# A change to a kernel

A Trainium2 kernel in raw Bass. Each change is traced through the code before it is run; then its result is given, and at the end why.

## The inputs

From the reference program:

~~~python
D_MODEL = 1024
BATCH = 1
SEQ = 256
DEPTH = 2
ROPE_THETA = 500000.0
NORM_EPS = 1e-6
LN_EPS = 1e-5
Q_BLOCK = 128
N_EVEN = (DEPTH + 1) // 2
N_ODD = DEPTH // 2
A_WIDTH = D_MODEL // 2
A_QK_DIM = 64
A_HEADS = A_WIDTH // (2 * A_QK_DIM)
A_V_DIM = 2 * A_QK_DIM
A_ROT = A_QK_DIM // 4
B_WIDTH = D_MODEL // 2
B_GROUPS = 4
B_GROUP_CH = B_WIDTH // B_GROUPS
B_CHUNK = 128
EVEN_IN = 3 * A_WIDTH + 2 * B_WIDTH
C_WIDTH = D_MODEL // 2
C_WINDOWS = (2, 4, 8, 16)
C_GROUPS = len(C_WINDOWS)
C_GROUP_CH = C_WIDTH // C_GROUPS
D_HEADS = 8
D_NOPE = 64
D_ROPE = 32
D_V = 64
D_Q_RANK = 384
D_KV_RANK = 256
D_WIDTH = D_HEADS * D_V
ODD_IN = C_WIDTH + D_Q_RANK + D_KV_RANK + D_ROPE
FFN_DENSE = 2816
N_EXPERTS = 8
TOP_K = 2
FFN_EXPERT = 3584
kernel_name = "hybrid_diffattn_sgu_pool_mla_moe"
~~~

The reference program's inputs, by name, type and shape:

~~~text
x: float32 [1, 256, 1024]
norm_mix_even: float32 [1, 1024]
w_in_even: float32 [1, 1024, 2560]
lam_q1: float32 [1, 64]
lam_k1: float32 [1, 64]
lam_q2: float32 [1, 64]
lam_k2: float32 [1, 64]
subln_g: float32 [1, 128]
sgu_ln_g: float32 [1, 512]
sgu_ln_b: float32 [1, 512]
sgu_w: float32 [1, 4, 128, 128]
sgu_b: float32 [1, 4, 128]
w_out_even: float32 [1, 1024, 1024]
norm_ffn_even: float32 [1, 1024]
ffn_wg: float32 [1, 1024, 2816]
ffn_wu: float32 [1, 1024, 2816]
ffn_wd: float32 [1, 2816, 1024]
norm_mix_odd: float32 [1, 1024]
w_in_odd: float32 [1, 1024, 1184]
pool_w: float32 [1, 4, 128, 128]
pool_scale: float32 [1, 512]
q_norm_g: float32 [1, 384]
w_uq: float32 [1, 384, 768]
kv_norm_g: float32 [1, 256]
w_ukv: float32 [1, 256, 1024]
w_out_odd: float32 [1, 1024, 1024]
norm_ffn_odd: float32 [1, 1024]
router: float32 [1, 1024, 8]
moe_wg: float32 [1, 8, 1024, 3584]
moe_wu: float32 [1, 8, 1024, 3584]
moe_wd: float32 [1, 8, 3584, 1024]
final_norm: float32 [1024]
~~~

## The kernel

This version passes the check below. Parts that the changes do not touch are left out, as marked.

~~~python
import math
from contextlib import ExitStack
import numpy as np
import concourse.bass as bass
from concourse import mybir
F32 = mybir.dt.float32
F32R = mybir.dt.float32r
I32 = mybir.dt.int32
ALU = mybir.AluOpType
ACT = mybir.ActivationFunctionType
AX = mybir.AxisListType
P = 128
D = 1024
S = 256
T = S // P
# ... lines 16 to 18 left out
MAPS = 8
# ... lines 20 to 25 left out
NE, FE = 8, 3584
FB = FE // 512
SLOTS = P
EXTRA = 2 * S // (SLOTS + 1)
ITEMS = NE + EXTRA
NEG = -1e30
CQ, CKV = 384, 256
WINDOWS = (2, 4, 8, 16)
CONST = {}
# ... lines 35 to 40 left out
def constants():
# ... lines 42 to 48 left out
    lower8 = (np.arange(NE)[None, :] < np.arange(NE)[:, None]).astype(np.float32).reshape(-1)
    parts = dict(ident=np.eye(P), causal=np.where(i[None, :] <= i[:, None], 0.0, NEG),
                 iota=np.tile(i, (P, 1)), before=(i[:, None] < i[None, :]), ones=np.ones((P, P)),
                 ropeA=rope(2 * A_HALF), ropeD=rope(2 * D_HALF),
                 lower8=np.tile(lower8, (P, 1)), iota8=np.tile(np.arange(NE), (P, 1)))
# ... lines 54 to 64 left out
        self.src, self.shape, self.quantum = src, shape, quantum
# ... lines 66 to 70 left out
def trunk(nc, A, consts_d, bands_d, out):
    units, groups = [], {}
    def add(name, src, shape, quantum):
# ... lines 74 to 76 left out
    def add_out(name, w):
        rows = w[512 * (name == "oe"):512 * (name == "oe") + 512, :].rearrange("(c p) n -> p c n", p=P)
        parts = 1 if name == "oe" else 2
# ... lines 80 to 90 left out
    def add_down(f):
        w = widths[f]
        rows = A["ffn_wd"][0][512 * f:512 * f + w, :].rearrange("(c p) n -> p c n", p=P)
# ... lines 94 to 146 left out
    with ExitStack() as ctx:
        def sbuf(name, shape, dt=F32, on=ctx):
            return on.enter_context(nc.sbuf_tensor(name, [P] + list(shape), dt))
        def sem(name):
            return ctx.enter_context(nc.semaphore(name))
# ... lines 152 to 157 left out
        slot_of = sbuf("slot_of", [T, ITEMS + 1])
        gate_of = sbuf("gate_of", [T, ITEMS])
        active = ctx.enter_context(nc.sbuf_tensor("active", [1, ITEMS + 1], I32))
        expert = ctx.enter_context(nc.sbuf_tensor("expert", [1, ITEMS], I32))
        xn = sbuf("xn", [T, D])
# ... lines 163 to 173 left out
        row_f = sbuf("row_f", [T, 2])
        row_of = ctx.enter_context(nc.sbuf_tensor("row_of", [P, T, 2], I32))
        gate_kept = sbuf("gate_kept", [T, 2])
# ... lines 177 to 208 left out
        pool_s = sbuf("pool_s", [4], on=odd)
        c_hi = sbuf("c_hi", [5, S], F32R, on=odd)
        c_lo = sbuf("c_lo", [5, S], F32R, on=odd)
# ... lines 212 to 230 stand in the diff
        hT_hi = sbuf("hT_hi", [2, 4, P], F32R)
        hT_lo = sbuf("hT_lo", [2, 4, P], F32R)
        y_lo = sbuf("y_lo", [D], F32R)
        pick = sbuf("pick", [T, SLOTS])
        pickT = sbuf("pickT", [S], F32R)
        ring_b = sbuf("ring_b", [RING2 - RING1, 4096])
# ... lines 237 to 242 stand in the diff
        pooledT = qf[:, :, :, :].rearrange("p t m d -> p (t m d)")[:, 0:4 * S].rearrange("p (g s) -> p g s", g=4)
        qf_junk = qf[:, :, :, :].rearrange("p t m d -> p t (m d)")
        ps = ctx.enter_context(nc.psum_tensor("ps", [P, 8, 512], F32))
        flat = ps[:, :, :].rearrange("p b n -> p (b n)")
        xs = nc.dram_tensor("xs", (ITEMS + 1, P, D), F32, kind="Internal").ap()
        def st(name, k=0, n=None):
            at, w = dict(SSQ=(0, 8), MS=(8, 8), ROOT=(16, 8), NEGMAX=(24, 8), ESUM=(32, 8), MAX=(40, 8), EINV=(48, 8),
                         SUM=(56, 2), NEGMU=(58, 2), VSQ=(60, 2), LDOT=(62, 2), LEXP=(64, 2), NLAM=(66, 1), TMP=(67, 1),
                         JUNK=(68, 1), MARK=(69, 1), LEFT=(70, 1), NEGMAX1=(72, 8), ESUM1=(80, 8),
                         EINV1=(88, 8), RSTD=(96, 2), LNBIAS=(98, 2), RSTDQK=(100, 4),
                         SUBC=(104, 1), TABLE=(105, 1))[name]
            return stats[:, at + k:at + k + (w if n is None else n)]
        def con(name):
            a, b = CONST[name]
            return table[:, a:b]
        ident = con("ident")
        def slot(s):
            return ring_a[:, s] if s < RING1 else ring_b[:, s - RING1]
        ident_in, const_in, x_in, lead_gain_in, grow_in, gain_in, even_in, bands_in, odd_in, rw_in = map(sem, (
            "ident_in", "const_in", "x_in", "lead_gain_in", "grow_in", "gain_in", "even_in", "bands_in", "odd_in", "rw_in"))
        loaded = [sem(f"loaded{s}") for s in range(RING2)]
        first_in = [sem(f"first_in{k}") for k in range(units[0].quanta - 1)]
        hi_done, lo_done, q_used = sem("hi_done"), sem("lo_done"), sem("q_used")
        t_ready = [sem("t_ready0"), sem("t_ready1")]
        t_free = [sem("t_free0"), sem("t_free1")]
        t_head, evacuated, kv_first = map(sem, ("t_head", "evacuated", "kv_first"))
        lead_gain_turned, lead_gain_done, gains_turned, gains_done = map(sem, (
            "lead_gain_turned", "lead_gain_done", "gains_turned", "gains_done"))
        ssq_done, ms_done, root_done, rstd_done = map(sem, ("ssq_done", "ms_done", "root_done", "rstd_done"))
        dve_chain = sem("dve_chain")
        lam_dot, lam_exp, roped = sem("lam_dot"), sem("lam_exp"), sem("roped")
        mu_done, vsq_done, ln_ready, ln_step, ln_applied = map(sem, (
            "mu_done", "vsq_done", "ln_ready", "ln_step", "ln_applied"))
        sgu_masked, ob_done, oa_done, od_done = map(sem, ("sgu_masked", "ob_done", "oa_done", "od_done"))
        scored, sc_read, negmax, exped, combined, o_ready = map(sem, (
            "scored", "sc_read", "negmax", "exped", "combined", "o_ready"))
        diag_done, row_done, fgate = sem("diag_done"), sem("row_done"), sem("fgate")
        fsilu, fmul, f_head, f_done, down_added = map(sem, ("fsilu", "fmul", "f_head", "f_done", "down_added"))
        kpe_done = sem("kpe_done")
        h_done = sem("h_done")
        logits_done, top_done, top_exp, sel_done, routed = map(sem, (
# ... lines 284 to 289 stand in the diff
        picked, gathered, pickT_ready, pickT_done, xg_head, xg_rest = map(sem, (
            "picked", "gathered", "pickT_ready", "pickT_done", "xg_head", "xg_rest"))
        silu_done, mul_done, hT_ready, hT_head, hT_rest = map(sem, (
            "silu_done", "mul_done", "hT_ready", "hT_head", "hT_rest"))
        y_head, y_rest, scattered, added, last_added = map(sem, (
            "y_head", "y_rest", "scattered", "added", "last_added"))
        y_half, scale_ready, out_ready, out_ready1, stored = map(sem, (
# ... lines 297 to 306 left out
        def _(sp):
# ... lines 308 to 311 left out
            per = lead.shape[0] // lead.quanta
            for k in range(lead.quanta):
                sp.dma_start(slot(0)[:, k * lead.quantum:(k + 1) * lead.quantum].rearrange("p (c n) -> p c n", c=per),
                             lead.src[:, per * k:per * (k + 1)]).then_inc(
                                 first_in[k] if k < lead.quanta - 1 else loaded[0], 16)
            sp.dma_start(table[:, P:CONSTS], consts_d[:, P:CONSTS]).then_inc(const_in, 16)
            for u, unit in enumerate(units):
# ... lines 319 to 323 left out
                sp.dma_start(slot(u % RING1)[:, 0:unit.size].rearrange("p (c n) -> p c n", c=unit.shape[0]),
                             unit.src).then_inc(loaded[u % RING1], 16)
# ... lines 326 to 344 left out
            def load_tokens(n):
                sp.wait_ge(xs_in, 16 * 2 * T)
                sp.wait_ge(gathered, 2 * n)
                sp.dma_start(xg_rows[:, :], xs[n]).then_inc(xg_loaded, 16)
            def keep_rows(n):
                sp.wait_ge(y_out, 2 * n + 3)
                sp.dma_start(xs[n], y_kept).then_inc(y_stored, 16)
# ... lines 352 to 366 left out
            sp.wait_ge(routed, 1)
# ... lines 368 to 374 left out
            for t in range(T):
                sp.wait_ge((out_ready, out_ready1)[t], 1)
                sp.dma_start(out[0].rearrange("(t p) d -> p t d", p=P)[:, t], xn[:, t, :]).then_inc(stored, 16)
            sp.wait_ge(stored, 16 * T)
        @block.gpsimd
        def _(pool):
# ... lines 381 to 394 left out
            pool.affine_select(out=sgu_w[:, :, :], in_=sgu_w[:, :, :], compare_op=ALU.is_ge, fill=0.0, base=0,
# ... lines 396 to 398 left out
            for t in range(T):
                vg = proj[:, t, 2048:2560]
                pool.tensor_scalar(vg, vg, st("ROOT", t, 1), st("LNBIAS", t, 1), ALU.mult, ALU.add).then_inc(ln_step, 1)
# ... lines 402 to 404 left out
                pool.tensor_tensor(vg, vg, gain[:, 512:1024], ALU.add).then_inc(ln_applied, 1)
# ... lines 406 to 410 left out
            pool.dma_start(pool_w[:, :, :], A["pool_w"][0].rearrange("g c d -> c g d")).then_inc(odd_in, 16)
            with nc.allow_non_contiguous_dma("512 words, once"):
                pool.dma_start(pool_s[:, :], A["pool_scale"][0].rearrange("(g d) -> d g", d=P)).then_inc(odd_in, 16)
# ... lines 414 to 421 stand in the diff
                for n in range(2):
                    pool.indirect_dma_start(xs.rearrange("n p d -> (n p) d"),
                                            bass.IndirectOffsetOnAxis(row_of[:, t, n:n + 1], 0), tokens[:, t, :],
                                            None).then_inc(xs_in, 16)
            pool.wait_ge(xs_in, 16 * 2 * T)
            pool.wait_ge(gathered, 2)
            pool.wait_ge(y_stored, 16 * (NE - 1) + 1)
            for n in range(2):
                if n:
                    pool.wait_ge(kept_added, T)
                for t in range(T):
                    pool.indirect_dma_start(tokens[:, t, :], None, xs.rearrange("n p d -> (n p) d"),
                                            bass.IndirectOffsetOnAxis(row_of[:, t, n:n + 1], 0)).then_inc(kept_in, 16)
        @block.scalar
        def _(act):
            split = [0]
            heads_made = [0]
            copy = nc.scalar.activation
# ... lines 440 to 444 left out
            def hi_upto(n):
                while split[0] < min(n, Q1):
# ... lines 447 to 455 left out
                    copy(w_hi[:, q % NQ, 0:w], slot(u % RING1)[:, k * w:(k + 1) * w], ACT.Copy).then_inc(hi_done, 1)
                    split[0] += 1
            def norm_sums(srcs, junk):
                for c, src in enumerate(srcs):
                    copy(junk[c], src, ACT.Square, accum_out=st("SSQ", c, 1)).then_inc(ssq_done, 1)
# ... lines 461 to 465 left out
            def root(n, w, at=0):
                act.wait_ge(ms_done, n)
                copy(st("ROOT", at, w), st("MS", at, w), ACT.Sqrt).then_inc(root_done, 1)
            def head(name, f, dst, chunks=2, base=0, g=None, each=None):
                k = fills[name] + f
                act.wait_ge(*filled(k))
                src = ps[:, fbank(k), 0:256 * chunks].rearrange("p (c s) -> p c s", c=chunks)
# ... lines 473 to 485 left out
            def evac(k, dst, src):
                act.wait_ge(*filled(k))
                copy(dst, src, ACT.Copy).then_inc(t_free[k % 2], 1)
# ... lines 489 to 492 left out
            def exponentials(L, ee, qt, maps):
                act.wait_ge(negmax, 2 * L + qt + 1)
                mine, neg, total = ((e_first, "NEGMAX", "ESUM"), (ee, "NEGMAX1", "ESUM1"))[qt]
# ... lines 496 to 540 left out
            copy(st("LEXP"), st("LDOT"), ACT.Exp).then_inc(lam_exp, 1)
# ... lines 542 to 588 left out
            for f, w in enumerate(widths):
# ... lines 590 to 594 left out
                copy(x, x, ACT.Silu).then_inc(fsilu, 1)
# ... lines 596 to 599 left out
                copy(f_hi[:, f % 2, 0:c, :], x, ACT.Copy).then_inc(f_head, 1)
# ... lines 601 to 644 left out
            for t in range(T):
                act.wait_ge(*((kv_first, 1) if t == 0 else (q_used, end("ukv"))))
                src = flat[:, 2048 * (1 - t):2048 * (1 - t) + 1024].rearrange("p (m d) -> p m d", m=MAPS)
# ... lines 648 to 662 left out
            for t in range(T):
                ins = copy(proj2[:, t, 0:512], ps[:, 2 + t, :], ACT.Copy, scale=st("RSTD", t, 1))
# ... lines 665 to 670 left out
            for f in range(4):
# ... lines 672 to 675 left out
                copy(xt_hi[:, f, :], ps[:, 6 + k % 2, 0:256], ACT.Copy, scale=pool_s[:, f:f + 1]).then_inc(t_head, 1)
# ... lines 677 to 682 left out
                evac(k, eT2[:, f // 2, 4 * (f % 2):4 * (f % 2) + 4, :],
                     ps[:, 6 + k % 2, :].rearrange("p (m s) -> p m s", m=4))
            hi_upto(b + 7)
            head_tile("od", 0)
# ... lines 687 to 692 stand in the diff
            evac(fills["router"], xT[:, 0:2, :], ps[:, 6 + fills["router"] % 2, :].rearrange("p (c s) -> p c s", c=2))
            act.wait_ge(h_done, 4)
            half_sums(1, (0,))
            k = fills["router"] + 2
# ... lines 697 to 700 left out
            copy(wts[:, :, 1:2], wts[:, :, 0:1], ACT.Exp).then_inc(top_exp, 1)
            assert split[0] == Q1
            def expert_head(i, q):
                j, k = q // 4, q % 4
                if k == 0:
                    fills_before = U1 // RING1 if j % RING2 < RING1 else 0
                    act.wait_ge(loaded[j % RING2], 16 * (fills_before + UI // RING2 * i + j // RING2 + 1))
                act.wait_ge(q_used, Q1 + QI * i + q - NQ + 1)
# ... lines 709 to 718 stand in the diff
                    act.wait_ge(q_used, Q1 + QI * (i + 1))
                nc.scalar.activation(y_kept[:, 512 * half:512 * half + 512], ps[:, 4 + half, :],
                                     ACT.Copy).then_inc(y_out, 1)
            def y_heads(i):
                for half in range(2):
# ... lines 724 to 727 left out
                    nc.scalar.activation(y_hi[:, 512 * half:512 * half + 512], ps[:, 4 + half, :],
                                         ACT.Copy).then_inc(y_head, 1)
            def item_heads(i, start, by_product):
# ... lines 731 to 737 left out
                def hT_heads(f):
                    act.wait_ge(hT_ready, FB * i + f + 1)
                    nc.scalar.activation(hT_hi[:, f % 2], ps[:, 7, :].rearrange("p (c s) -> p c s", c=4),
                                         ACT.Copy).then_inc(hT_head, 1)
                for f in range(FB):
                    if f:
                        heads_ahead(("gate", f))
# ... lines 745 to 750 left out
                    if by_product and f == 3:
                        act.wait_ge(pickT_ready, i - NE + 2)
                        nc.scalar.activation(pickT[:, :], ps[:, 6, 0:S], ACT.Copy).then_inc(pickT_done, 1)
# ... lines 754 to 756 left out
                if not by_product:
                    gathered_heads(i + 1)
                if not by_product:
                    heads_upto(QI + NQ)
                    y_rows(i, 0)
                    heads_upto(QI + NQ + 1)
                    y_rows(i, 1)
# ... lines 764 to 772 stand in the diff
                item_heads(i, AHEAD, False)
            item_heads(NE - 1, AHEAD, True)
            act.wait_ge(routed, 1)
            extra_count = act.value_load(active[0:1, 0:1], min_val=0, max_val=EXTRA)
            with act.Fori(NE, ITEMS) as i:
                with act.If(extra_count + NE - i > 0):
                    y_heads(i - 1)
                    gathered_heads(i)
                    item_heads(i, 0, True)
            copy(st("TABLE"), ident[:, 0:1], ACT.Sqrt)
# ... lines 783 to 789 left out
            copy(xn[:, 1, :], xn[:, 1, :], ACT.Copy, scale=st("ROOT", 1, 1)).then_inc(out_ready1, 1)
        @block.vector
        def _(dve):
# ... lines 793 to 795 left out
            def link(ins):
                chain[0] += 1
                ins.then_inc(dve_chain, 1)
                dve.wait_ge(dve_chain, chain[0])
            def lo_upto(n):
                while split[0] < min(n, Q1):
# ... lines 802 to 805 left out
                    v.tensor_tensor(w_lo[:, q % NQ, 0:w], slot(u % RING1)[:, k * w:(k + 1) * w],
                                    w_hi[:, q % NQ, 0:w].bitcast(F32), ALU.subtract).then_inc(lo_done, 1)
# ... lines 808 to 811 left out
            def mean_eps(w, width, eps=NORM_EPS, src="SSQ"):
                v.tensor_scalar(st("MS", 0, w), st(src, 0, w), 1.0 / width, eps, ALU.mult, ALU.add).then_inc(ms_done, 1)
# ... lines 814 to 826 left out
            def rest(name, f, dst, chunks=2, base=0, g=None, each=None):
# ... lines 828 to 830 left out
                src = ps[:, fbank(k), 0:256 * chunks].rearrange("p (c s) -> p c s", c=chunks)
# ... lines 832 to 843 left out
            def rest_tile(name, t, each=None):
# ... lines 845 to 847 left out
                src = ps[:, 6 + k % 2, :].rearrange("p (c s) -> p c s", c=4)
# ... lines 849 to 855 left out
            def rope(x, tab, half, G, tmp):
                a, _ = CONST[tab]
# ... lines 858 to 870 left out
            def evac(k, dst, src):
                dve.wait_ge(*filled(k))
                v.tensor_copy(dst, src).then_inc(t_free[k % 2], 1)
# ... lines 874 to 878 left out
            def scores0(L, scale, bank):
                dve.wait_ge(scored, 3 * L + 1)
                v.scalar_tensor_tensor(out=e_first, in0=ps[:, bank:bank + 2, :].rearrange("p b (m k) -> p (b m) k", k=P),
                                       scalar=scale, in1=causal, op0=ALU.mult, op1=ALU.add).then_inc(sc_read, 1)
# ... lines 883 to 885 left out
            def scores1(L, ee, scale, bank, half):
# ... lines 887 to 890 left out
                v.scalar_tensor_tensor(out=mine[:, :, P:S], in0=sc[:, :, P:S], scalar=scale, in1=causal[:, 0:4, :],
                                       op0=ALU.mult, op1=ALU.add).then_inc(sc_read, 1)
# ... lines 893 to 897 left out
            def combine(ee, qt):
                dve.wait_ge(exped, qt + 1)
                inv, total = (("EINV", "ESUM"), ("EINV1", "ESUM1"))[qt]
# ... lines 901 to 910 left out
            def residual(half, done, banks, scale=False):
                dve.wait_ge(q_used, done)
                for t in range(T):
                    hb = h[:, t, 512 * half:512 * half + 512]
                    src = ps[:, banks[t] + half * (banks[2]), :]
# ... lines 916 to 1033 left out
            row = rrow[:, :].rearrange("p (u s) -> p u s", u=1)
            for f, w in enumerate(widths):
# ... lines 1036 to 1050 left out
                v.tensor_tensor(f_lo[:, f % 2, 0:c, :], x, f_hi[:, f % 2, 0:c, :].bitcast(F32),
                                ALU.subtract).then_inc(f_done, 1)
# ... lines 1053 to 1071 left out
            v.tensor_scalar(st("MS", 2, 2), st("SSQ", 2, 2), 1.0 / CKV, NORM_EPS, ALU.mult, ALU.add).then_inc(ms_done, 1)
# ... lines 1073 to 1076 left out
            v.tensor_copy(kf[:, :, :, D_NOPE:D_QK], kpe.to_broadcast([P, T, MAPS, 2 * D_HALF])).then_inc(kpe_done, 1)
# ... lines 1078 to 1101 left out
            for f in range(4):
# ... lines 1103 to 1105 left out
                v.scalar_tensor_tensor(out=xt_lo[:, f, :], in0=ps[:, 6 + k % 2, 0:256], scalar=pool_s[:, f:f + 1],
                                       in1=xt_hi[:, f, :].bitcast(F32), op0=ALU.mult,
                                       op1=ALU.subtract).then_inc(t_free[k % 2], 1)
# ... lines 1109 to 1130 left out
            v.tensor_tensor(rwg[:, :, :], rw[:, :, :], gcol[:, GCOLS["norm_ffn_odd"]:GCOLS["norm_ffn_odd"] + KC].rearrange(
                "p (c u) -> p c u", u=1).to_broadcast([P, KC, NE]), ALU.mult).then_inc(rwg_done, 1)
# ... lines 1133 to 1154 left out
            lower = con("lower8").rearrange("p (a b) -> p a b", a=NE)
            for t in range(T):
                mine = lg[:, t, :].rearrange("p (a u) -> p a u", u=1).to_broadcast([P, NE, NE])
                other = lg[:, t, :].rearrange("p (u b) -> p u b", u=1).to_broadcast([P, NE, NE])
                v.tensor_tensor(cmp1[:, t], other, mine, ALU.is_gt)
                ins = v.tensor_tensor(cmp2[:, t], other, mine, ALU.is_equal)
            link(ins)
            both = con("lower8").rearrange("p (u c) -> p u c", u=1).to_broadcast([P, T, NE * NE])
            flat1, flat2 = (c[:, :, :, :].rearrange("p t a b -> p t (a b)") for c in (cmp1, cmp2))
            link(v.tensor_tensor(flat2, flat2, both, ALU.mult))
            link(v.tensor_tensor(flat1, flat1, flat2, ALU.add))
            link(v.reduce_sum(rank[:, :, :], cmp1[:, :, :, :], AX.X))
            v.tensor_scalar(sel[:, :, :], rank[:, :, :], 2.0, None, ALU.is_lt).then_inc(sel_done, 1)
# ... lines 1168 to 1172 left out
            v.memset(slot_of[:, :, ITEMS:ITEMS + 1], -1.0)
            link(v.memset(expert[0:1, 0:NE], 0))
            k = fills["prefix"]
            dve.wait_ge(*filled(k))
            v.tensor_copy(over[:, 2, :], ps[:, 6 + k % 2, 16:24])
            link(v.tensor_scalar(place[:, :, :], ps[:, 6 + k % 2, 0:T * NE].rearrange("p (t n) -> p t n", t=T), 1.0, None,
# ... lines 1179 to 1245 stand in the diff
                v.tensor_tensor(w_lo[:, (Q1 + q) % NQ, 0:1024], slot(j % RING2)[:, 1024 * k:1024 * k + 1024],
                                w_hi[:, (Q1 + q) % NQ, 0:1024].bitcast(F32), ALU.subtract).then_inc(lo_done, 1)
            def choose(n):
# ... lines 1249 to 1259 stand in the diff
                    dve.wait_ge(kept_added, T)
                v.scalar_tensor_tensor(out=h[:, t, :], in0=tokens[:, t, :], scalar=gate_kept[:, t, n:n + 1], in1=h[:, t, :],
                                       op0=ALU.mult, op1=ALU.add).then_inc(kept_added, 1)
            def y_rests(n, half):
                dve.wait_ge(y_head, 2 * n + half + 1)
                v.tensor_tensor(y_lo[:, 512 * half:512 * half + 512], ps[:, 4 + half, :],
                                y_hi[:, 512 * half:512 * half + 512].bitcast(F32),
                                ALU.subtract).then_inc(y_rest, 1)
            def add_rows(i, n, signal, half):
                cols = slice(512 * half, 512 * half + 512)
                dve.wait_ge(scattered, 2 * n + half + 1)
                for t in range(T):
                    v.scalar_tensor_tensor(out=h[:, t, cols], in0=ps[:, 2 * (t + 1) + half, :],
                                           scalar=gate_of[:, t, bass.ds(i, 1)], in1=h[:, t, cols],
                                           op0=ALU.mult, op1=ALU.add).then_inc(signal, 1)
            def with_gain(half, after):
                cols = slice(512 * half, 512 * half + 512)
                dve.wait_ge(last_added, after)
                v.tensor_tensor(xn[:, 1, cols], h[:, 1, cols], gain[:, cols], ALU.mult).then_inc(scale_ready, 1)
            def item_rests(i, start, by_product, kept=False):
# ... lines 1280 to 1286 left out
                def hT_rests(f):
                    dve.wait_ge(hT_head, FB * i + f + 1)
                    v.tensor_tensor(hT_lo[:, f % 2], ps[:, 7, :].rearrange("p (c s) -> p c s", c=4),
                                    hT_hi[:, f % 2].bitcast(F32), ALU.subtract).then_inc(hT_rest, 1)
                for f in range(FB):
                    if f:
                        rests_ahead(("gate", f))
# ... lines 1294 to 1301 left out
                    if kept and f >= 3:
# ... lines 1303 to 1305 left out
                if not by_product:
                    rests_upto(QI)
                    gathered_rests(i + 1)
                    rests_upto(QI + AHEAD)
                else:
                    rests_upto(QI)
# ... lines 1312 to 1327 stand in the diff
            extra_count = dve.value_load(active[0:1, 0:1], min_val=0, max_val=EXTRA)
            with dve.Fori(NE, ITEMS) as i:
                with dve.If(extra_count + NE - i > 0):
# ... lines 1331 to 1333 left out
                    gathered_rests(i)
                    item_rests(i, 0, True)
            dve.wait_ge(gain_in, 16 * 4)
            dve.wait_ge(y_stored, 16 * (NE - 1) + 1)
# ... lines 1338 to 1345 left out
            link(v.tensor_tensor(st("SSQ", 0, 2), st("SSQ", 0, 2), st("SSQ", 2, 2), ALU.add))
# ... lines 1347 to 1349 left out
            v.scalar_tensor_tensor(out=xn[:, 0, :], in0=h[:, 0, :], scalar=st("ROOT", 0, 1),
                                   in1=gain[:, :], op0=ALU.mult, op1=ALU.mult).then_inc(out_ready, 1)
        @block.tensor
        def _(pe):
# ... lines 1354 to 1367 left out
            def keep_pace(n, bank, w):
                for _ in range(n):
                    pe.matmul(ps[:, bank, 0:w], ident, table[:, 0:w], start=True, stop=True)
# ... lines 1371 to 1438 left out
            pe.transpose(ps[:, 5, 0:KC], grow[0:KC, :], ident[0:KC, 0:KC]).then_inc(lead_gain_turned, 1)
# ... lines 1440 to 1447 left out
            for kq in range(4):
# ... lines 1449 to 1452 left out
                if kq == 0:
                    pe.wait_ge(grow_in, 16 * 6)
                    pe.transpose(ps[:, 4, 0:NG], grow[0:NG, :], ident[0:NG, 0:NG]).then_inc(gains_turned, 1)
# ... lines 1456 to 1561 left out
            def ffn_up(f, name):
                w, part, base = widths[f], int(name == "up"), 4 if f == 1 else 0
# ... lines 1564 to 1773 left out
            for f in range(2, 4):
                turn("router", f, h_chunk)
            keep_pace(2, 5, 256)
# ... lines 1777 to 1783 stand in the diff
            o = ps[:, 6 + k % 2, :]
            pe.matmul(o[:, 0:NE], before, sel[:, 0, :], start=True, stop=True)
            pe.matmul(o[:, NE:2 * NE], before, sel[:, 1, :], start=True, stop=False)
# ... lines 1787 to 1793 stand in the diff
                    pe.wait_ge(xg_loaded, 16 * n)
                else:
                    pe.wait_ge(picked, 1)
                for c in range(KC):
                    o = ps[:, c // 4, P * (c % 4):P * (c % 4 + 1)]
                    if moved:
                        ins = pe.transpose(o, xg_rows[:, P * c:P * (c + 1)], ident)
# ... lines 1801 to 1804 left out
                    if c % 4 == 3:
                        ins.then_inc(gathered, 1)
            def gate_up(i, part, quanta_of, first, f):
                for kq in quanta_of:
                    q = 4 * first + kq
                    if f == 0 and part == 0 and kq in (0, 2):
                        pe.wait_ge(xg_rest, 2 * i + 1 + kq // 2)
                    pe.wait_ge(lo_done, Q1 + QI * i + q + 1)
                    for c in range(2):
                        kc = 2 * kq + c
                        ins = three(ps[:, 2 * (f % 2) + part, :], xg_hi[:, kc, :], xg_lo[:, kc, :], (Q1 + q) % NQ,
                                    512 * c, 512 * c + 512, kc == 0, kc == KC - 1)
                    ins.then_inc(q_used, 1)
            def item(i, by_product):
# ... lines 1819 to 1834 left out
                for f in range(FB):
# ... lines 1836 to 1847 left out
                    if f == 2 and by_product:
                        pe.wait_ge(picked, i - NE + 3)
# ... lines 1850 to 1888 left out
            pe.wait_ge(routed, 1)
# ... lines 1890 to 1912 left out
~~~

## The check

Each version is built for the chip and then run in the instruction-level simulator with its race detector on. The run must end, and the outputs must be finite and agree with the reference within bounds. A version can fail by a data race, a semaphore race, a deadlock, NaN or inf, wrong values, a read of memory that it has not written, or a refusal by the build. The simulator fills memory that was never written with NaN and refuses most reads of bytes that still belong to an earlier tile.

## Change 1, to the kernel above

~~~diff
--- before.py
+++ after.py
@@ -212,19 +212,6 @@
         odd.close()
         route = ExitStack()
         xT = sbuf("xT", [KC, S], on=route)
-        lg = sbuf("lg", [T, NE], on=route)
-        top = sbuf("top", [T, 8], on=route)
-        cmp1 = sbuf("cmp1", [T, NE, NE], on=route)
-        cmp2 = sbuf("cmp2", [T, NE, NE], on=route)
-        rank = sbuf("rank", [T, NE], on=route)
-        sel = sbuf("sel", [T, NE], on=route)
-        gate = sbuf("gate", [T, NE], on=route)
-        gtmp = sbuf("gtmp", [T, NE], on=route)
-        place = sbuf("place", [T, NE], on=route)
-        over = sbuf("over", [4, NE], on=route)
-        wts = sbuf("wts", [T, 4], on=route)
-        rows = sbuf("rows", [T, ITEMS], on=route)
-        valid = sbuf("valid", [T, ITEMS], on=route)
         route.close()
         xg_hi = sbuf("xg_hi", [KC, P], F32R)
         xg_lo = sbuf("xg_lo", [KC, P], F32R)
@@ -237,6 +224,18 @@
         g_act = xn[:, 0, 0:512]
         g_mul = xn[:, 0, 512:1024]
         y_kept = xn[:, 1, :]
+        taken = [0]
+        def small(*shape):
+            a = taken[0]
+            taken[0] += math.prod(shape)
+            flat_part = xn[:, 1, a:taken[0]]
+            if len(shape) == 2:
+                return flat_part.rearrange("p (a b) -> p a b", a=shape[0])
+            return flat_part.rearrange("p (a b c) -> p a b c", a=shape[0], b=shape[1])
+        lg, top, rank, sel, gate, gtmp, place = (small(T, NE) for _ in range(7))
+        cmp1, cmp2 = small(T, NE, NE), small(T, NE, NE)
+        over, wts = small(4, NE), small(T, 4)
+        rows, valid, more = small(T, ITEMS), small(T, ITEMS), small(T, 1)
         e_first = xn[:, 0, :].rearrange("p (m k) -> p m k", m=MAPS)
         kf = xn[:, :, 0:768].rearrange("p t (m d) -> p t m d", m=MAPS)
         bands = eT2[:, :, :, :].rearrange("p t m q -> p (t m q)")[:, 0:4 * 384].rearrange("p (g s) -> p g s", g=4)
@@ -284,6 +283,7 @@
             "logits_done", "top_done", "top_exp", "sel_done", "routed"))
         rwg_done = sem("rwg_done")
         xn_done = sem("xn_done")
+        weighted, pool_chain = sem("weighted"), sem("pool_chain")
         zeroed, xs_cleared, rows_done, xs_in, xg_loaded = map(sem, (
             "zeroed", "xs_cleared", "rows_done", "xs_in", "xg_loaded"))
         y_out, y_stored, kept_in, kept_added = map(sem, ("y_out", "y_stored", "kept_in", "kept_added"))
@@ -414,8 +414,88 @@
             pool.wait_ge(zeroed, 1)
             pool.dma_start(xs.rearrange("n p d -> p n d"), zeros[:, :].rearrange("p (u d) -> p u d", u=1).to_broadcast(
                 [P, ITEMS + 1, D])).then_inc(xs_cleared, 16)
+            g = nc.gpsimd
+            settled = [0]
+            def settle(ins):
+                settled[0] += 1
+                ins.then_inc(pool_chain, 1)
+                pool.wait_ge(pool_chain, settled[0])
+            def total(dst, parts, op=ALU.add):
+                settle(g.tensor_tensor(dst, parts[0], parts[1], op))
+                for part in parts[2:]:
+                    settle(g.tensor_tensor(dst, dst, part, op))
+            lower = con("lower8").rearrange("p (a b) -> p a b", a=NE)
+            def gates():
+                pool.wait_ge(weighted, 1)
+                for n in range(2):
+                    settle(g.tensor_scalar(gtmp[:, :, :], rank[:, :, :], float(n), None, ALU.is_equal))
+                    dst = gate if n == 0 else gtmp
+                    settle(g.tensor_tensor(dst[:, :, :], gtmp[:, :, :], wts[:, :, 2 + n:3 + n].to_broadcast([P, T, NE]), ALU.mult))
+                settle(g.tensor_tensor(gate[:, :, :], gate[:, :, :], gtmp[:, :, :], ALU.add))
+                g.tensor_copy(gate_of[:, :, 0:NE], gate[:, :, :])
+            def extras():
+                settle(g.tensor_scalar(over[:, 0, :], over[:, 2, :], float(SLOTS), None, ALU.is_gt))
+                o_row = over[:, 0, :].rearrange("p (u b) -> p u b", u=1)
+                settle(g.tensor_tensor(cmp1[:, 0], o_row.to_broadcast([P, NE, NE]), lower, ALU.mult))
+                total(over[:, 1, :], [cmp1[:, 0, :, b] for b in range(NE)])
+                g.tensor_scalar(place[:, :, :], slot_of[:, :, 0:NE], -float(SLOTS), None, ALU.add)
+                one = cmp2[:, 0, 0:EXTRA, :]
+                nth = con("iota8")[:, 0:EXTRA].rearrange("p (x u) -> p x u", u=1).to_broadcast([P, EXTRA, NE])
+                settle(g.tensor_tensor(one, over[:, 1, :].rearrange("p (u b) -> p u b", u=1).to_broadcast([P, EXTRA, NE]),
+                                     nth, ALU.subtract))
+                settle(g.tensor_scalar(one, one, 0.0, None, ALU.is_equal))
+                settle(g.tensor_tensor(one, one, o_row.to_broadcast([P, EXTRA, NE]), ALU.mult))
+                total(over[:, 3, 0:EXTRA], [cmp2[:, 0, 0:EXTRA, b] for b in range(NE)])
+                which = con("iota8").rearrange("p (u b) -> p u b", u=1).to_broadcast([P, EXTRA, NE])
+                settle(g.tensor_tensor(cmp2[:, 1, 0:EXTRA, :], one, which, ALU.mult))
+                total(over[0:1, 0, 0:1], [over[0:1, 3, x:x + 1] for x in range(EXTRA)])
+                total(over[:, 2, 0:EXTRA], [cmp2[:, 1, 0:EXTRA, b] for b in range(NE)])
+                g.tensor_copy(active[0:1, 0:1], over[0:1, 0, 0:1])
+                g.tensor_copy(expert[0:1, NE:ITEMS], over[0:1, 2, 0:EXTRA])
+                for src, dst in ((place, slot_of), (gate, gate_of)):
+                    for t in range(T):
+                        row = src[:, t, :].rearrange("p (u b) -> p u b", u=1).to_broadcast([P, EXTRA, NE])
+                        ins = g.tensor_tensor(cmp1[:, t, 0:EXTRA, :], row, one, ALU.mult)
+                    settle(ins)
+                    total(dst[:, :, NE:ITEMS], [cmp1[:, :, 0:EXTRA, b] for b in range(NE)])
+                settle(g.memset(st("JUNK"), 0.0))
+            def token_rows():
+                slots = slot_of[:, :, 0:ITEMS]
+                g.tensor_scalar(valid[:, :, :], slots, 0.0, None, ALU.is_ge)
+                settle(g.tensor_scalar(rows[:, :, :], slots, float(SLOTS), None, ALU.is_lt))
+                settle(g.tensor_tensor(valid[:, :, :], valid[:, :, :], rows[:, :, :], ALU.mult))
+                nth = con("iota")[:, 0:ITEMS].rearrange("p (u n) -> p u n", u=1).to_broadcast([P, T, ITEMS])
+                settle(g.tensor_scalar(rows[:, :, :], nth, float(SLOTS), 1.0, ALU.mult, ALU.add))
+                settle(g.tensor_tensor(rows[:, :, :], rows[:, :, :], slots, ALU.add))
+                used = over[:, 3, 0:EXTRA].rearrange("p (u n) -> p u n", u=1).to_broadcast([P, T, EXTRA])
+                settle(g.tensor_tensor(valid[:, :, NE:ITEMS], valid[:, :, NE:ITEMS], used, ALU.mult))
+                settle(g.tensor_tensor(rows[:, :, :], rows[:, :, :], valid[:, :, :], ALU.mult))
+                places = [rows[:, :, n:n + 1] for n in range(ITEMS)]
+                total(row_f[:, :, 0:1], places)
+                most = row_f[:, :, 1:2]
+                settle(g.tensor_scalar(most, places[0], 0.0, None, ALU.add))
+                for part in places[1:]:
+                    settle(g.tensor_tensor(more, part, most, ALU.subtract))
+                    settle(g.tensor_scalar(more, more, 0.0, None, ALU.max))
+                    settle(g.tensor_tensor(most, most, more, ALU.add))
+                settle(g.tensor_tensor(row_f[:, :, 0:1], row_f[:, :, 0:1], row_f[:, :, 1:2], ALU.subtract))
+                g.tensor_scalar(row_of[:, :, :], row_f[:, :, :], -1.0, None, ALU.add).then_inc(rows_done, 1)
+            def kept_gates():
+                kept = NE - 1
+                for n in range(2):
+                    settle(g.tensor_tensor(valid[:, :, 0:kept], rows[:, :, 0:kept], row_f[:, :, n:n + 1].to_broadcast(
+                        [P, T, kept]), ALU.subtract))
+                    settle(g.tensor_scalar(valid[:, :, 0:kept], valid[:, :, 0:kept], 0.0, None, ALU.is_equal))
+                    settle(g.tensor_tensor(valid[:, :, 0:kept], valid[:, :, 0:kept], gate_of[:, :, 0:kept], ALU.mult))
+                    total(gate_kept[:, :, n:n + 1], [valid[:, :, m:m + 1] for m in range(kept)])
             pool.wait_ge(xn_done, T)
             gains((A["final_norm"], D))
+            pool.wait_ge(picked, 1)
+            gates()
+            extras()
+            token_rows()
+            kept_gates()
+            g.memset(st("LEFT"), 0.0).then_inc(y_stored, 1)
             pool.wait_ge(xs_cleared, 16)
             pool.wait_ge(rows_done, 1)
             for t in range(T):
@@ -687,6 +767,7 @@
             hi_upto(b + 8)
             head_tile("od", 1)
             hi_upto(end("oo_att", 0) + 3)
+            copy(st("TABLE"), ident[:, 0:1], ACT.Sqrt)
             act.wait_ge(h_done, 3)
             half_sums(0)
             hi_upto(Q1)
@@ -709,10 +790,13 @@
                 nc.scalar.activation(w_hi[:, (Q1 + q) % NQ, 0:1024], slot(j % RING2)[:, 1024 * k:1024 * k + 1024],
                                      ACT.Copy).then_inc(hi_done, 1)
             def gathered_heads(n):
-                for b in range(2):
-                    act.wait_ge(gathered, 2 * n + b + 1)
-                    nc.scalar.activation(xg_hi[:, 4 * b:4 * b + 4, :], ps[:, b, :].rearrange("p (c s) -> p c s", s=P),
-                                         ACT.Copy).then_inc(xg_head, 1)
+                act.wait_ge(gathered, 2 * (n + 1))
+                nc.scalar.activation(xg_hi[:, :, :], ps[:, 0:2, :].rearrange("p b (c s) -> p (b c) s", s=P),
+                                     ACT.Copy).then_inc(xg_head, 2)
+            def first_heads(b):
+                act.wait_ge(gathered, b + 1)
+                nc.scalar.activation(xg_hi[:, 4 * b:4 * b + 4, :], ps[:, b, :].rearrange("p (c s) -> p c s", s=P),
+                                     ACT.Copy).then_inc(xg_head, 1)
             def y_rows(i, half):
                 if half == 0:
                     act.wait_ge(y_stored, 16 * i + 1)
@@ -764,9 +848,9 @@
                     heads_upto(QI + AHEAD)
             for q in range(NQ - 1):
                 expert_head(0, q)
-            gathered_heads(0)
+            for b in range(2):
+                first_heads(b)
             copy(st("MARK"), ident[:, 0:1], ACT.Copy).then_inc(y_out, 1)
-            copy(st("LEFT"), ident[:, 0:1], ACT.Copy).then_inc(y_stored, 1)
             for q in range(NQ - 1, AHEAD):
                 expert_head(0, q)
             with act.Fori(0, NE - 1) as i:
@@ -1179,67 +1263,11 @@
                                  ALU.add))
             link(v.tensor_tensor(place[:, :, :], place[:, :, :], sel[:, :, :], ALU.mult))
             link(v.tensor_scalar(slot_of[:, :, 0:NE], place[:, :, :], -1.0, None, ALU.add))
-            def gates():
+            def weights():
                 dve.wait_ge(top_exp, 1)
                 link(v.tensor_scalar(wts[:, :, 2:3], wts[:, :, 1:2], 1.0, None, ALU.add))
                 link(v.reciprocal(wts[:, :, 2:3], wts[:, :, 2:3]))
-                link(v.tensor_tensor(wts[:, :, 3:4], wts[:, :, 1:2], wts[:, :, 2:3], ALU.mult))
-                for n in range(2):
-                    link(v.tensor_scalar(gtmp[:, :, :], rank[:, :, :], float(n), None, ALU.is_equal))
-                    dst = gate if n == 0 else gtmp
-                    link(v.tensor_tensor(dst[:, :, :], gtmp[:, :, :], wts[:, :, 2 + n:3 + n].to_broadcast([P, T, NE]), ALU.mult))
-                link(v.tensor_tensor(gate[:, :, :], gate[:, :, :], gtmp[:, :, :], ALU.add))
-                v.tensor_copy(gate_of[:, :, 0:NE], gate[:, :, :])
-            def extras():
-                link(v.tensor_scalar(over[:, 0, :], over[:, 2, :], float(SLOTS), None, ALU.is_gt))
-                o_row = over[:, 0, :].rearrange("p (u b) -> p u b", u=1)
-                link(v.tensor_tensor(cmp1[:, 0], o_row.to_broadcast([P, NE, NE]), lower, ALU.mult))
-                link(v.reduce_sum(over[:, 1, :], cmp1[:, 0], AX.X))
-                v.tensor_scalar(place[:, :, :], slot_of[:, :, 0:NE], -float(SLOTS), None, ALU.add)
-                one = cmp2[:, 0, 0:EXTRA, :]
-                nth = con("iota8")[:, 0:EXTRA].rearrange("p (x u) -> p x u", u=1).to_broadcast([P, EXTRA, NE])
-                link(v.tensor_tensor(one, over[:, 1, :].rearrange("p (u b) -> p u b", u=1).to_broadcast([P, EXTRA, NE]),
-                                     nth, ALU.is_equal))
-                link(v.tensor_tensor(one, one, o_row.to_broadcast([P, EXTRA, NE]), ALU.mult))
-                v.reduce_sum(over[:, 3, 0:EXTRA], one, AX.X)
-                which = con("iota8").rearrange("p (u b) -> p u b", u=1).to_broadcast([P, EXTRA, NE])
-                link(v.tensor_tensor(cmp2[:, 1, 0:EXTRA, :], one, which, ALU.mult))
-                v.reduce_sum(over[0:1, 0, 0:1], over[0:1, 3, 0:EXTRA], AX.X)
-                link(v.reduce_sum(over[:, 2, 0:EXTRA], cmp2[:, 1, 0:EXTRA, :], AX.X))
-                v.tensor_copy(active[0:1, 0:1], over[0:1, 0, 0:1])
-                v.tensor_copy(expert[0:1, NE:ITEMS], over[0:1, 2, 0:EXTRA])
-                for src, dst in ((place, slot_of), (gate, gate_of)):
-                    for t in range(T):
-                        row = src[:, t, :].rearrange("p (u b) -> p u b", u=1).to_broadcast([P, EXTRA, NE])
-                        ins = v.tensor_tensor(cmp1[:, t, 0:EXTRA, :], row, one, ALU.mult)
-                    link(ins)
-                    link(v.reduce_sum(dst[:, :, NE:ITEMS], cmp1[:, :, 0:EXTRA, :], AX.X))
-                v.memset(st("JUNK"), 0.0).then_inc(routed, 1)
-                dve.wait_ge(routed, 1)
-            def token_rows():
-                slots = slot_of[:, :, 0:ITEMS]
-                v.tensor_scalar(valid[:, :, :], slots, 0.0, None, ALU.is_ge)
-                link(v.tensor_scalar(rows[:, :, :], slots, float(SLOTS), None, ALU.is_lt))
-                link(v.tensor_tensor(valid[:, :, :], valid[:, :, :], rows[:, :, :], ALU.mult))
-                nth = con("iota")[:, 0:ITEMS].rearrange("p (u n) -> p u n", u=1).to_broadcast([P, T, ITEMS])
-                v.scalar_tensor_tensor(out=rows[:, :, :], in0=nth, scalar=float(SLOTS), in1=slots, op0=ALU.mult, op1=ALU.add)
-                used = over[:, 3, 0:EXTRA].rearrange("p (u n) -> p u n", u=1).to_broadcast([P, T, EXTRA])
-                link(v.tensor_tensor(valid[:, :, NE:ITEMS], valid[:, :, NE:ITEMS], used, ALU.mult))
-                link(v.scalar_tensor_tensor(out=rows[:, :, :], in0=rows[:, :, :], scalar=1.0, in1=valid[:, :, :], op0=ALU.add,
-                                            op1=ALU.mult))
-                for t in range(T):
-                    v.reduce_sum(row_f[:, t, 0:1], rows[:, t, :], AX.X)
-                    ins = v.reduce_max(row_f[:, t, 1:2], rows[:, t, :], AX.X)
-                link(ins)
-                link(v.tensor_tensor(row_f[:, :, 0:1], row_f[:, :, 0:1], row_f[:, :, 1:2], ALU.subtract))
-                v.tensor_scalar(row_of[:, :, :], row_f[:, :, :], -1.0, None, ALU.add).then_inc(rows_done, 1)
-            def kept_gates():
-                kept = NE - 1
-                for n in range(2):
-                    link(v.tensor_tensor(valid[:, :, 0:kept], rows[:, :, 0:kept], row_f[:, :, n:n + 1].to_broadcast(
-                        [P, T, kept]), ALU.is_equal))
-                    link(v.tensor_tensor(valid[:, :, 0:kept], valid[:, :, 0:kept], gate_of[:, :, 0:kept], ALU.mult))
-                    link(v.reduce_sum(gate_kept[:, :, n:n + 1], valid[:, :, 0:kept], AX.X))
+                v.tensor_tensor(wts[:, :, 3:4], wts[:, :, 1:2], wts[:, :, 2:3], ALU.mult).then_inc(weighted, 1)
             def expert_rest(i, q):
                 j, k = q // 4, q % 4
                 dve.wait_ge(hi_done, Q1 + QI * i + q + 1)
@@ -1249,11 +1277,14 @@
                 for t in range(T):
                     ins = v.tensor_scalar(pick[:, t, :], con("iota"), slot_of[:, t, bass.ds(n, 1)], None, ALU.is_equal)
                 ins.then_inc(picked, 1)
-            def gathered_rests(n, halves=range(2)):
-                for b in halves:
-                    dve.wait_ge(xg_head, 2 * n + b + 1)
-                    v.tensor_tensor(xg_lo[:, 4 * b:4 * b + 4, :], ps[:, b, :].rearrange("p (c s) -> p c s", s=P),
-                                    xg_hi[:, 4 * b:4 * b + 4, :].bitcast(F32), ALU.subtract).then_inc(xg_rest, 1)
+            def gathered_rests(n):
+                dve.wait_ge(xg_head, 2 * (n + 1))
+                v.tensor_tensor(xg_lo[:, :, :], ps[:, 0:2, :].rearrange("p b (c s) -> p (b c) s", s=P),
+                                xg_hi[:, :, :].bitcast(F32), ALU.subtract).then_inc(xg_rest, 2)
+            def first_rests(b):
+                dve.wait_ge(xg_head, b + 1)
+                v.tensor_tensor(xg_lo[:, 4 * b:4 * b + 4, :], ps[:, b, :].rearrange("p (c s) -> p c s", s=P),
+                                xg_hi[:, 4 * b:4 * b + 4, :].bitcast(F32), ALU.subtract).then_inc(xg_rest, 1)
             def kept_rows(n, t):
                 dve.wait_ge(kept_in, 16 * T * (n + 1))
                 if n:
@@ -1312,16 +1343,13 @@
             choose(0)
             for q in range(NQ - 2):
                 expert_rest(0, q)
-            gathered_rests(0, (0,))
+            first_rests(0)
             expert_rest(0, NQ - 2)
-            gathered_rests(0, (1,))
+            first_rests(1)
             expert_rest(0, NQ - 1)
-            gates()
-            extras()
-            token_rows()
+            weights()
             for q in range(NQ, AHEAD):
                 expert_rest(0, q)
-            kept_gates()
             with dve.Fori(0, NE - 1) as i:
                 item_rests(i, AHEAD, False)
             item_rests(NE - 1, AHEAD, True, kept=True)
@@ -1777,7 +1805,7 @@
             pe.wait_ge(*emptied(fills["router"] + 2))
             pe.wait_ge(*emptied(fills["router"] + 3))
             logits(4, KC).then_inc(logits_done, 1)
-            keep_pace(8, 5, 256)
+            keep_pace(5, 5, 256)
             k = fills["prefix"]
             pe.wait_ge(sel_done, 1)
             before, ones = con("before"), con("ones")
@@ -1787,7 +1815,7 @@
             pe.matmul(o[:, NE:2 * NE], ones, sel[:, 0, :], start=False, stop=True)
             pe.matmul(o[:, 2 * NE:3 * NE], ones, sel[:, 0, :], start=True, stop=False)
             pe.matmul(o[:, 2 * NE:3 * NE], ones, sel[:, 1, :], start=False, stop=True).then_inc(t_ready[k % 2], 1)
-            keep_pace(5, 5, 256)
+            keep_pace(3, 5, 256)
             pe.wait_ge(xn_done, 2)
             def gather(n, moved):
                 if moved:
~~~

### Trace

1. The diff, in order.
   - Thirteen routing buffers lose their own SBUF and become `small(...)` slices of `xn[:, 1, :]`, which is also `y_kept`. A new `more` joins them.
   - New semaphores are `weighted` and `pool_chain`.
   - GpSimd gains `settle`, `total`, `gates`, `extras`, `token_rows` and `kept_gates`, a wait on `picked`, and a `LEFT` memset that increments `y_stored`.
   - ScalarE gains a Sqrt table copy. `gathered_heads` covers banks 0 and 1 at once with an increment of 2, `first_heads(b)` is added, and the `LEFT` copy goes.
   - VectorE loses the four routing functions and keeps `weights()`. `gathered_rests` becomes one instruction with an increment of 2, and `first_rests(b)` is added.
   - TensorE `keep_pace` counts fall from 8 to 5 and from 5 to 3.

2. Space inside `xn[:, 1, :]`. `EXTRA = 512 // 129 = 3` and `ITEMS = 11`. Seven buffers of 16 give 112. `cmp1` and `cmp2` of 128 each reach 368. `over` (32) and `wts` (8) reach 408. `rows` and `valid` (22 each) and `more` (2) reach 454, below 1024. The SBUF total shrinks, so no space question arises.

3. Does `y_kept` overwrite routing data still in use? ScalarE `y_rows(i, 0)` runs `act.wait_ge(y_stored, 16 * i + 1)`. For i = 0 the value needed is 1, and it now comes from `g.memset(st("LEFT"), 0.0).then_inc(y_stored, 1)`, issued after `kept_gates()`, whose last `total` is settled. For i = 3 the value is 49: that 1 plus three stores. Each store waits `y_out >= 2n + 3`: MARK's 1 and two halves per item, so no 16 can arrive before the 1. The aliasing closes on this side. Earlier users of `xn` before `lg` is written stand partly in lines left out.

4. Batched gather counts. `first_heads(0)` and `first_heads(1)` raise `xg_head` to 1 and 2, and `first_rests` waits for 1 and 2. For n = 1, `gathered_heads` waits `gathered >= 4` and adds 2, giving 4; `gathered_rests(1)` waits for 4. TensorE waits `xg_rest >= 2 * i + 1 + kq // 2`: for i = 1 that is 3 and 4, both met by the jump from 2 to 4. For n = 7, heads wait for 16 and rests for 16. `ps[:, 0:2, :]` viewed as eight chunks of 128 matches `xg_hi`'s `[8, 128]`. The counts agree.

5. GpSimd operands. Everything named in the new functions lies in SBUF: `xn` slices, `table`, `slot_of`, `gate_of`, `gate_kept`, `row_f`, `row_of`, `active`, `expert`, `stats`. The PSUM read into `over[:, 2, :]` stays on VectorE. No PSUM operand reaches GpSimd.

6. Are the inputs complete before GpSimd reads them? `pool.wait_ge(picked, 1)` follows `choose(0)` on VectorE, which comes after the linked writes of `slot_of`; `over[:, 2, :]` precedes those on the same queue with linked instructions behind it. `wts[:, :, 3:4]` carries `weighted`, and `gates()` waits for 1 first. `rank` was finished before `sel_done`. Dependent GpSimd pairs mostly pass through `settle`; the unsettled `valid` compare is followed by a settled `rows` compare before `valid` is read. The Trainium skill's GPSIMD page warns that consecutive Pool instructions are no barrier between cores, but these operands keep each partition on its own core.

7. Arithmetic. `is_equal` against a tensor becomes subtract, then compare with 0, on small integers, which is exact. The maximum becomes `most + max(part - most, 0)`, also exact. `rows` is `(128n + 1 + slot) * valid`, the same as `(128n + slot + 1) * valid` before. Replacing reductions by repeated adds keeps the values.

8. Which increments left with the removed block? The old end of `extras()` reads `v.memset(st("JUNK"), 0.0).then_inc(routed, 1)`, followed by `dve.wait_ge(routed, 1)`. The new one reads `settle(g.memset(st("JUNK"), 0.0))`. Inside `settle` the only increment is `ins.then_inc(pool_chain, 1)`. So does anything else raise `routed`? Of the new lines, `rows_done`, `y_stored`, `weighted`, `pool_chain`, `xg_head` and `xg_rest` are incremented; none increments `routed`. The removed memset was its only printed increment.

9. Who still waits for it? `sp.wait_ge(routed, 1)`, `act.wait_ge(routed, 1)` after `item_heads(NE - 1, AHEAD, True)`, and `pe.wait_ge(routed, 1)` all remain unconditional, before the extra items. An increment in lines left out would have to be a second one in the earlier version, against waits that need only 1; nothing printed suggests it. With `routed` at 0, all three queues stop. The fixed items themselves do not need `routed` in the printed lines, so execution can reach SP's and ScalarE's waits.

10. Could the rest finish without it? The output stores on SP come after its wait, and ScalarE's final `out_ready1` comes after its own. `sp.wait_ge(stored, 16 * T)` is therefore never reached. No branch goes around.

11. Other candidates for an earlier failure. VectorE reads `active` in `dve.value_load` without a `routed` wait, but `kept=True` places `kept_rows` before it. That waits for `kept_in`, raised by GpSimd gathers issued after the settled routing chain and `rows_done`. The printed read is ordered. The columns of `gate_of` read by `add_rows` are ordered through ScalarE's `y_stored` wait for the first rows. `keep_pace` writes only scratch matmul output in bank 5, and fewer of them removes no semaphore.

12. Weighing. The aliasing, counts and arithmetic hold on printed lines. The lost `routed` increment is met on every schedule: SP, ScalarE and TensorE are expected to wait for a value of 1 that nothing supplies. A race in unseen early `xn` uses is only a possibility. The forecast is a deadlock.

Verdict before the run: it deadlocks (chance of passing: 4 in 100).

### Result

The version deadlocked.

~~~text
DeadlockException: Deadlock detected!
simulate(): machine quiescent with 28 timeline(s) still parked — deadlock:
  core 0 I-2125: parked on SemWait { wait: SyncWait { sync_type: semaphore, id: 171, ant_name: Some("routed"), wait_mode: sem_ge_imm, wait_value: Some(1), wait_reg: None }, receive_overhead_ns: 4 }
  core 0 I-384: parked on SemWait { wait: SyncWait { sync_type: semaphore, id: 171, ant_name: Some("routed"), wait_mode: sem_ge_imm, wait_value: Some(1), wait_reg: None }, receive_overhead_ns: 0 }
  core 0 I-4339: parked on SemWait { wait: SyncWait { sync_type: semaphore, id: 196, ant_name: Some("y_head"), wait_mode: sem_ge_reg, wait_value: None, wait_reg: Some("DVE_tmp_4336") }, receive_overhead_ns: 7 }
  core 0 I-8492: parked on SemWait { wait: SyncWait { sync_type: semaphore, id: 197, ant_name: Some("y_rest"), wait_mode: sem_ge_imm, wait_value: Some(1), wait_reg: None }, receive_overhead_ns: 29 }
[cut]
~~~

## Trying a fix

Steps 8 and 9 found it: the two printed parks on "routed", semaphore 171, need 1, which the `JUNK` memset no longer adds. The `y_head` and `y_rest` parks likely follow behind it. The memset on GpSimd must signal again, after `extras()` is written; the message is cut.

~~~diff
--- before.py
+++ after.py
@@ -459,5 +459,6 @@
                     settle(ins)
                     total(dst[:, :, NE:ITEMS], [cmp1[:, :, 0:EXTRA, b] for b in range(NE)])
-                settle(g.memset(st("JUNK"), 0.0))
+                g.memset(st("JUNK"), 0.0).then_inc(routed, 1)
+                pool.wait_ge(routed, 1)
             def token_rows():
                 slots = slot_of[:, :, 0:ITEMS]
~~~

The memset follows the writes of `active`, `expert` and the extra columns of `slot_of` and `gate_of`, so the three queues wake to finished data. Its wait keeps the ordering that `settle` gave, and `settled` stays in step with `pool_chain`, since neither counts this memset. The extra items and the output run under this change for the first time, so a hidden race or wrong value there remains possible, though their printed counts agree. Chance of passing: 88 in 100.

The patched version passed the check.

The run confirms that the missing `routed` increment was the fault; the patched version was not run on a chip. The patch cures it and keeps the routing on GpSimd. `pool.wait_ge(routed, 1)` stands in for the wait that `settle` made, so no overlap of the change is given up. A separate memset after the last settled `total` of `extras()` could have carried the increment instead. In the try, "likely" marks a guess, about the other two parks. That the extra items run is not shown either: `act.If(extra_count + NE - i > 0)` decides it, and the value of `active` is not printed.

## Why change 1 failed

A wait for at least 1 passes only if some instruction adds that 1. The rule is in the code, in `sp.wait_ge(routed, 1)` and its two fellows. Before the change the VectorE memset at the end of the extras supplied it, after the copies into `active` and `expert`, which are not linked themselves but have linked instructions behind them. A chip would hang too, since the debugging page of the Trainium skill lists unsatisfiable semaphore waits as a cause of hangs; not run.

The trace in hindsight. The forecast was right, by the real cause, and step 8 decided it. The 454 words and the counts 49, 3, 4 and 16 recount correctly. Step 9's "all three queues stop" is confirmed for two `routed` waits; the printed message is cut. The `y_rest` park waits for a fixed 1 and names no engine; if it is TensorE's, step 12 may have placed TensorE at the wrong wait, and the lines that would show it are left out. Step 2's "The SBUF total shrinks" does not follow: the thirteen buffers were already freed by `route.close()` before `xg_hi`, `xg_lo` and the buffers after them, which together need more, so the peak need not fall. Its conclusion about space holds. Step 11's "The printed read is ordered" rests on left-out lines, since the call of `kept_rows` is not printed. Step 10's "No branch goes around" rests partly on left-out lines as well. The patched version changes only the end of `extras()` and passes, so for the simulated inputs it settles the doubts about the `xn` aliasing, the batched gather counts and the read of `active`.

To carry over. When a block moves to another engine and its chaining helper is swapped, list every semaphore the old block incremented and, for each that some queue still waits on, find an instruction that still adds the count after the writes it announces, in whichever block; a helper that increments its own chain semaphore does not replace a cross-engine signal.
